# A change to a kernel

A Trainium2 kernel in Tile. Each change is traced through the code before it is run; then its result is given, and at the end why.

## The inputs

From the reference program:

~~~python
D_MODEL = 1024
BATCH = 1
SEQ = 1024
DEPTH = 1
PLE_DIM = 256
ATTN_HEADS = 8
ATTN_KV_HEADS = 2
ATTN_HEAD_DIM = 64
ATTN_GROUPS = ATTN_HEADS // ATTN_KV_HEADS
WINDOW = 128
ATTN_BLOCK = 128
ROPE_THETA = 10000.0
DN_HEADS = 4
DN_HEAD_DIM = 128
DN_CONV = 4
DN_CHUNK = 64
D_FF = 4 * D_MODEL
EPS = 1e-6
ATTN_Q = ATTN_HEADS * ATTN_HEAD_DIM
ATTN_KV = ATTN_KV_HEADS * ATTN_HEAD_DIM
DN_W = DN_HEADS * DN_HEAD_DIM
MIX_WIDTH = ATTN_Q + DN_W
SPLIT_SIZES = (ATTN_Q, ATTN_KV, ATTN_KV, DN_W, DN_W, DN_W, DN_W, DN_HEADS, DN_HEADS)
D_IN = sum(SPLIT_SIZES)
CONV_CH = 3 * DN_W
D_MIX = D_MODEL
POOL_WINDOWS = (2, 4, 8, 16)
POOL_GROUPS = len(POOL_WINDOWS)
POOL_CH = 64
POOL_WIDTH = POOL_GROUPS * POOL_CH
MAX_WIN = max(POOL_WINDOWS)
HGRN_WIDTH = D_MIX - POOL_WIDTH
HGRN_HEAD_DIM = 128
HGRN_HEADS = HGRN_WIDTH // HGRN_HEAD_DIM
CHUNK = 64
D_FF_2 = 4 * D_MODEL
RMS_EPS = 1e-5
IN_WIDTH = POOL_WIDTH + 4 * HGRN_WIDTH
_drawn_inputs = setup_inputs
def setup_inputs(seed=0):
    out = dict(first_inputs(seed))
    for name, value in second_inputs(seed + 1).items():
        if name != "x":
            out[name + "_2"] = value
    return out
def setup_inputs(seed=0):
    import zlib
    import numpy as np
    out = dict(_drawn_inputs(seed))
    spreads = {}
    factors = {'norm_mix': 3.431,
     'dn_norm': 5.731,
     'sinks': 64.0,
     'norm_mlp': 8.507,
     'norm_ple': 200.0,
     'p': 6.068,
     'w_ple_gate': 8.0,
     'w_ple_proj': 6.09}
    for name, (base, spread) in spreads.items():
        noise = np.random.default_rng([zlib.crc32(name.encode()), seed]).standard_normal(out[name].shape)
        drawn = base * np.exp(spread * noise) if base else spread * noise
        out[name] = __import__('jax').numpy.asarray(drawn.astype(out[name].dtype))
    for name, factor in factors.items():
        out[name] = (out[name] * factor).astype(out[name].dtype)
    return out
~~~

## The kernel

This version passes the check below. Parts that the changes do not touch are left out, as marked.

~~~python
import numpy as np
from contextlib import ExitStack
import concourse.bass as bass
import concourse.tile as tile
from concourse import mybir
from concourse._compat import with_exitstack
F32 = mybir.dt.float32
F32R = mybir.dt.float32r
I32 = mybir.dt.int32
ACTF = mybir.ActivationFunctionType
ALU = mybir.AluOpType
AX = mybir.AxisListType
S = 1024
D = 1024
KD = D // 128
H = 512
NC = S // 128
COLS = {}
_n = 0
for _name, _w in [
    ("norm_mix", 8), ("norm_mlp", 8), ("norm_ple", 8), ("norm_final", 8), ("norm_mix_2", 8),
    ("norm_mlp_2", 8), ("final_2", 8), ("conv", 48), ("dn_norm", 1), ("hgrn_g", 6), ("lb", 6),
    ("pool_scale", 2), ("a_log", 4), ("dt_bias", 4), ("sinks", 8), ("pool_inv", 2),
]:
    COLS[_name] = (_n, _n + _w)
    _n += _w
NSMALL = _n
CC = {}
_n = 0
for _name, _w in [
    ("ident", 128), ("ones", 128), ("perm", 128), ("triu", 128), ("slow", 128), ("masks", 7 * 128),
    ("amask", 256), ("sel", 8), ("pool_first", 32),
]:
    CC[_name] = (_n, _n + _w)
    _n += _w
NCONST, NFIRST = _n, 384
TAPS = None
BK = {}
@with_exitstack
def block_kernel(ctx: ExitStack, tc: tile.TileContext, A):
    nc = tc.nc
    V, SC, G, PE = nc.vector, nc.scalar, nc.gpsimd, nc.tensor
    const = ctx.enter_context(tc.tile_pool(name="const", bufs=1))
    pt = ctx.enter_context(tc.tile_pool(name="pt", bufs=2))
    pw = ctx.enter_context(tc.tile_pool(name="pw", bufs=3))
    pu = ctx.enter_context(tc.tile_pool(name="pu", bufs=32))
    ph = ctx.enter_context(tc.tile_pool(name="ph", bufs=1))
    pd = ctx.enter_context(tc.tile_pool(name="pd", bufs=1))
    psm = ctx.enter_context(tc.tile_pool(name="psm", bufs=2, space=bass.MemoryType.PSUM))
    psx = ctx.enter_context(tc.tile_pool(name="psx", bufs=2, space=bass.MemoryType.PSUM))
    dram = ctx.enter_context(tc.tile_pool(name="dram", bufs=1, space=bass.MemoryType.DRAM))
    def tl(pool, tag, bufs, w=H, dt=F32):
        return pool.tile([128, w], dt, tag=tag, name=tag, bufs=bufs)
    def tt(tag):
        return tl(pt, tag, TBUFS[tag])
    def ty(i):
        return tl(ph, f"y{i}", NY[i])
    def tz():
        return tl(ph, "z", NZ)
    def tx():
        return tl(ph, "x", NX, H + 3)
    def td(role, lane, dt=F32):
        return tl(pd, f"{role}{lane}", 2 if role == "tmp" else 1, dt=dt)
    turn = [0, 0, 0]
    def nxt(i, n):
        turn[i] = (turn[i] + 1) % n
        return turn[i]
    def tr(dt=F32):
        i = nxt(0, 24)
        return td(ROLES[i // 3], i % 3, dt)
    def th(h, k):
        i = HTAGS[h][k]
        return tx()[:, 0:H] if i == "x" else tz() if i == "z" else ty(int(i))
    def tu():
        return pu.tile([128, H], F32R, tag="u", name="u")
    def mmps():
        return psm.tile([128, H], F32, tag="m", name="m")
    def axps(lane=None):
        lane = nxt(1, 3) if lane is None else lane
        return psx.tile([128, H], F32, tag=f"x{lane}", name=f"x{lane}")
    def sm(w, tag):
        return tl(pt, tag, 3, w)
    def tap(name, t):
        if TAPS is not None and name in TAPS:
            nc.sync.dma_start(out=TAPS[name], in_=t)
    smalls = const.tile([128, NSMALL], F32, name="smalls")
    nc.scalar.dma_start(out=smalls, in_=A["smalls"])
    consts = [const.tile([128, n], F32, name=f"consts{i}") for i, n in enumerate((NFIRST, NCONST - NFIRST))]
    def small(name, i=0, n=1):
        a = COLS[name][0] + i
        return smalls[:, a:a + n]
    def cst(name):
        a, b = CC[name]
        return consts[0][:, a:b] if b <= NFIRST else consts[1][:, a - NFIRST:b - NFIRST]
    ident, ones, triu, slow = cst("ident"), cst("ones"), cst("triu"), cst("slow")
    def mask(l):
        return cst("masks")[:, l * 128:(l + 1) * 128]
    def b4(ap, n=4):
        return ap.unsqueeze(1).to_broadcast([128, n, 128])
    def g4(t, n=4):
        return t.rearrange("p (a b) -> p a b", a=n)
    def col4(ap3):
        return ap3.to_broadcast([128, ap3.shape[1], 128])
    def odd(t, l, n=1):
        if n == 1:
            return t.rearrange("p (n x b) -> p n x b", x=2, b=1 << l)[:, :, 1]
        return t.rearrange("p (c n x b) -> p c n x b", c=n, x=2, b=1 << l)[:, :, :, 1]
    def odd4(ap, l):
        a = odd(ap, l)
        return a.unsqueeze(1).to_broadcast([128, 4] + list(a.shape[1:]))
    def half4(t, l):
        return t[:, 0:256].rearrange("p (c n b) -> p c n b", c=4, b=1 << l)
    def hs(h):
        return slice(h * H, (h + 1) * H)
    def cs(c):
        return slice(c * 128, (c + 1) * 128)
    def split(src, hi, lo, eng=V):
        SC.copy(hi, src)
        eng.tensor_tensor(lo, src, hi.bitcast(F32), ALU.subtract)
    early = []
    def load_w(src, queue=nc.sync):
        if early and queue is nc.sync:
            return early.pop(0)
        raw = tl(pw, "wr", 2, 1024)[:, :src.shape[-1]]
        queue.dma_start(out=raw, in_=src)
        hi, lo = [tl(pw, t, 3, 1024, F32R)[:, :src.shape[-1]] for t in ("wh", "wl")]
        split(raw, hi, lo)
        return hi, lo
    def acc(ps, w, off, x):
        whi, wlo = w
        for k, (xh, xl) in enumerate(x):
            s = slice(off + k * 128, off + (k + 1) * 128)
            PE.matmul(ps, whi[:, s], xh, start=(k == 0), stop=False)
            PE.matmul(ps, whi[:, s], xl, start=False, stop=False)
            PE.matmul(ps, wlo[:, s], xh, start=False, stop=(k == len(x) - 1))
    def rsqrt(v, r, a):
        V.tensor_scalar(r.bitcast(I32), v.bitcast(I32), 1, None, ALU.arith_shift_right)
        V.tensor_scalar(r.bitcast(I32), r.bitcast(I32), -1.0, float(0x5F3759DF), ALU.mult, ALU.add)
        for _ in range(3):
            V.tensor_tensor(a, r, r, ALU.mult)
            V.scalar_tensor_tensor(a, v, -0.5, a, ALU.mult, ALU.mult)
            V.scalar_tensor_tensor(r, a, 1.5, r, ALU.add, ALU.mult)
        return r
    def rms(x, eps, r=None):
        a = tt("ac")
        SC.activation(a, x[0], ACTF.Square)
        for k in range(1, KD):
            sq = tt("sq")
            if r is not None and k % 2:
                G.tensor_tensor(sq, x[k], x[k], ALU.mult)
            else:
                SC.activation(sq, x[k], ACTF.Square)
            V.tensor_tensor(a, a, sq, ALU.add)
        yield
        ps = axps()
        for c in range(4):
            PE.matmul(ps[:, c:c + 1], a[:, cs(c)], ones[:, 0:1], start=True, stop=True)
        v, r, w = sm(4, "v4"), sm(4, "r4") if r is None else r, sm(4, "a4")
        V.tensor_scalar(v, ps[:, 0:4], 1.0 / D, eps, ALU.mult, ALU.add)
        rsqrt(v, r, w)
        d = tt("ac")
        V.tensor_tensor(g4(d), b4(ident), col4(r.unsqueeze(2)), ALU.mult)
        yield
        ps = axps()
        PE.matmul(ps, ones, d, start=True, stop=True)
        return ps
    def scaled(x, g, r):
        u = []
        for k in range(KD):
            f = tt("f")
            V.scalar_tensor_tensor(f, x[k], g[:, k:k + 1], r, ALU.mult, ALU.mult)
            hi, lo = tu(), tu()
            split(f, hi, lo, G if k % 2 else V)
            u.append((hi, lo))
        return u
    def normed(x, g, eps):
        return scaled(x, g, (yield from rms(x, eps)))
    def proj(u, srcs, evac, halves=(0, 1), head=0, tail=0, between=None, per=1):
        n = len(srcs)
        two = lambda a, b: [range(i, min(i + 2, b)) for i in range(a, b, 2)]
        steps = [(g, (h,)) for h in halves for g in two(0, head)]
        steps += [(g, halves) for g in two(head, n - tail)]
        steps += [(g, (h,)) for h in halves for g in two(n - tail, n)]
        for g, hv in steps:
            ws = [load_w(srcs[i]) for i in g]
            for h in hv:
                for i, w in zip(g, ws):
                    for m in range(per):
                        ps = mmps()
# ... lines 190 to 195 left out
    def run(*tasks):
        for t in tasks:
            for _ in t:
                pass
    def value(task):
        while True:
            try:
                next(task)
            except StopIteration as e:
                return e.value
    beside = []
    def tick():
        for t in beside[:]:
            if next(t, "end") == "end":
                beside.remove(t)
    def aside(task):
        next(task)
        beside.append(task)
    def weave(tasks, fill=None, rate=1.0):
        tasks, live, due = list(tasks), {}, 0.0
# ... lines 216 to 230 left out
    def mix_new(name):
        return {"d": dram.tile([D, S], F32, name=name), "u": {}, "done": set()}
    def mix_out(mix, i, h, f, direct):
        mix["done"].add((h, i))
        if direct:
            hi, lo = tu(), tu()
            split(f, hi, lo)
            mix["u"][h, i] = (hi, lo)
        else:
            nc.sync.dma_start(out=mix["d"][cs(i), hs(h)], in_=f)
    def mix_in(mix, h, rows):
        x = []
        for i in rows:
            if (h, i) not in mix["u"]:
                f = tt("f")
                nc.sync.dma_start(out=f, in_=mix["d"][cs(i), hs(h)])
                hi, lo = tu(), tu()
                split(f, hi, lo)
                mix["u"][h, i] = (hi, lo)
            x.append(mix["u"][h, i])
        return x
    def mixed(mix, h, rows):
        while not all((h, i) in mix["done"] for i in rows):
            yield
    def out_first(mix, rows, W, per, src, dst, *halves):
        n = [0]
        def ev(i, h, ps):
            n[0] += 1
            f = tt(("sq", "ac")[n[0] % 2])
            nc.sync.dma_start(out=f, in_=src[cs(i), hs(h)])
            V.tensor_tensor(f, ps, f, ALU.add)
            nc.sync.dma_start(out=dst[cs(i), hs(h)], in_=f)
        x = {}
        for h in halves:
            yield from mixed(mix, h, rows)
            x[h] = mix_in(mix, h, rows)
        yield from proj(x, W, ev, halves, per=per)
    def out_last(mix, rows, W, per, src, h):
        def ev(i, h, ps):
            x = th(h, i)
            nc.sync.dma_start(out=x, in_=src[cs(i), hs(h)])
            V.tensor_tensor(x, ps, x, ALU.add)
            hh[h][i] = x
        yield from mixed(mix, h, rows)
        yield from proj({h: mix_in(mix, h, rows)}, W, ev, (h,), per=per)
    def head_out(lane, new, o, eps, gcol, gate, mix, i, h, direct, row=None):
        sq = new()
        SC.activation(sq, o, ACTF.Square)
        v, r, a = sm(4, "hv"), sm(4, "hr"), sm(4, "ha")
        V.tensor_reduce(v, g4(sq), AX.X, ALU.add)
        if row is not None:
            V.tensor_tensor(v, v, row, ALU.mult)
# ... lines 283 to 285 left out
        if row is not None:
            V.tensor_tensor(r, r, row, ALU.mult)
        G.tensor_tensor(g4(o), g4(o), col4(r.unsqueeze(2)), ALU.mult)
        yield
        ps = axps(lane)
        for c in range(4):
            PE.transpose(ps[:, cs(c)], o[:, cs(c)], ident)
        f = new()
        V.scalar_tensor_tensor(f, ps, gcol, gate, ALU.mult, ALU.mult)
        mix_out(mix, i, h, f, direct)
    class Parts(list):
        def __init__(self, f):
            self.f, self.task = f, [None, None]
        def __call__(self):
            def go(h):
                self.append((yield from self.f(h)))
            h = self.task.index(None)
            self.task[h] = go(h)
            aside(self.task[h])
        def __getitem__(self, h):
            if len(self) <= h:
                run(*self.task[:h + 1])
            return list.__getitem__(self, h)
    def norm(gname, eps):
        return Parts(lambda h: normed(hh[h], small(gname, 0, KD), eps))
    xs, hm = dram.tile([D, S], F32, name="xs"), dram.tile([D, S], F32, name="hm")
# ... lines 312 to 314 left out
    r8 = const.tile([128, NC], F32, name="r8")
    def start(h):
        for k in range(KD):
            t = th(h, k)
            nc.sync.dma_start(out=t, in_=A["xT"][cs(k), hs(h)])
            xx[h].append(t)
        for k in range(KD):
            hi, lo, g = tu(), tu(), small("norm_mix", k)
            SC.activation(hi, xx[h][k], ACTF.Copy, scale=g)
            V.scalar_tensor_tensor(lo, xx[h][k], g, hi.bitcast(F32), ALU.mult, ALU.subtract)
            xg[h].append((hi, lo))
        Rs[h] = td("b", 1 + h)
        SC.copy(Rs[h], value(rms(xx[h], 1e-6, r8[:, 4 * h:4 * h + 4])))
    early += [load_w(A["w_in"][16 + i], nc.scalar) for i in range(2)]
    nc.scalar.dma_start(out=consts[0], in_=A["consts"][:, 0:NFIRST])
    start(0)
    nc.scalar.dma_start(out=consts[1], in_=A["consts"][:, NFIRST:])
    ba = const.tile([128, 64], F32, name="ba")
    ba3 = ba.rearrange("p (c x) -> p c x", c=NC)
    wba = const.tile([128, 128], F32R, name="wba")
# ... lines 335 to 338 left out
    SC.copy(w3[:, :, 0:8], r3)
    V.tensor_tensor(w3[:, :, 8:16], r3, w3[:, :, 0:8].bitcast(F32), ALU.subtract)
    def gates_in(h):
        ps = mmps()
# ... lines 343 to 348 left out
        for c in range(4):
            PE.matmul(baT[:, c * 8:c * 8 + 8], baF[0:16, cs(c)], cst("sel")[0:16, :], start=True, stop=True)
        V.tensor_tensor(
            ba3[:, 4 * h:4 * h + 4], baT[:, 0:32].rearrange("p (c x) -> p c x", c=4),
            r8[:, 4 * h:4 * h + 4].unsqueeze(2).to_broadcast([128, 4, 8]), ALU.mult,
        )
    def attn_in():
# ... lines 356 to 358 left out
        def rope_in(h):
            for t, n in ((cosT, "cos"), (sinT, "sin")):
                nc.scalar.dma_start(out=t[h], in_=A[n][:, hs(h)])
                G.tensor_tensor(t[h], t[h], Rs[h], ALU.mult)
        def ev(i, h, ps):
# ... lines 364 to 367 left out
            if i < 5:
                PE.matmul(pp, cst("perm"), x, start=True, stop=True)
                t = tt("r")
                V.tensor_tensor(t, pp, sinT[h], ALU.mult)
                G.tensor_tensor(x, x, cosT[h], ALU.mult)
                G.tensor_tensor(d, x, t, ALU.add)
            else:
                for c in range(4):
                    PE.transpose(pp[:, cs(c)], x[:, cs(c)], ident)
                V.tensor_tensor(g4(d), g4(pp), col4(r8[:, 4 * h:4 * h + 4].unsqueeze(2)), ALU.mult)
        rope_in(0)
        t = proj(xg, [A["w_in"][16 + i] for i in range(6)], ev, head=6)
        for i in range(XB):
            next(t)
        start(1)
        rope_in(1)
        for i in range(6 - XB):
            next(t)
        gates_in(0)
        u[0] = scaled(xx[0], small("norm_mix", 0, KD), Rs[0])
        run(t)
        gates_in(1)
        u[1] = scaled(xx[1], small("norm_mix", 0, KD), Rs[1])
        return dst[:4], dst[4], dst[5]
    qkv = attn_in()
    def c3(name, w=32):
        t = const.tile([128, w], F32, name=name)
        return t, t.rearrange("p (c x) -> p c x", x=4)
    beta, beta3 = c3("beta")
    tmp, tmp3 = c3("tmp")
    SC.activation(beta3, ba3[:, :, 0:4], ACTF.Sigmoid)
    xa, xa3 = c3("xa")
    V.tensor_tensor(xa3, ba3[:, :, 4:8], small("dt_bias", 0, 4).unsqueeze(1).to_broadcast([128, NC, 4]), ALU.add)
    ea = const.tile([128, 4], F32, name="ea")
    SC.activation(ea, small("a_log", 0, 4), ACTF.Exp)
    SC.activation(tmp, xa, ACTF.Abs)
    SC.activation(tmp, tmp, ACTF.Exp, scale=-1.0)
    zz, _ = c3("zz")
    V.tensor_scalar(zz, tmp, 2.0, None, ALU.add)
    V.reciprocal(zz, zz)
    V.tensor_tensor(zz, zz, tmp, ALU.mult)
    z2, _ = c3("z2")
    V.tensor_tensor(z2, zz, zz, ALU.mult)
    V.tensor_scalar(tmp, z2, 1.0 / 17, 1.0 / 15, ALU.mult, ALU.add)
    for i in (13, 11, 9, 7, 5, 3, 1):
        V.tensor_tensor(tmp, tmp, z2, ALU.mult)
        V.tensor_scalar(tmp, tmp, 1.0 / i, None, ALU.add)
    V.scalar_tensor_tensor(tmp, tmp, 2.0, zz, ALU.mult, ALU.mult)
    V.scalar_tensor_tensor(tmp, xa, 0.0, tmp, ALU.max, ALU.add)
    gg, gg3 = c3("gg")
    V.tensor_tensor(gg3, tmp3, ea.unsqueeze(1).to_broadcast([128, NC, 4]), ALU.mult)
    V.tensor_scalar(gg, gg, -1.0, None, ALU.mult)
    ps = axps()
    PE.matmul(ps[:, 0:32], triu, gg, start=True, stop=True)
    PE.matmul(ps[:, 32:64], slow, gg, start=True, stop=True)
    PE.matmul(ps[:, 64:96], ones, gg, start=True, stop=True)
    dec, dec3 = c3("dec", 96)
    SC.activation(dec, ps[:, 0:96], ACTF.Exp)
    eG3, ekd3, dl3 = dec3[:, 0:8], dec3[:, 8:16], dec3[:, 16:24]
    neg, neg3 = c3("neg")
    V.tensor_scalar(neg, dec[:, 0:32], -1.0, None, ALU.mult)
    tap("gg", gg)
    tap("beta", beta)
    def attn(lane, qr, kr, vT, n, kv):
        blocks = [n] if n == 0 else [n - 1, n]
        nb = len(blocks)
        w = nb * 128
        r = slice(kv * 64, kv * 64 + 64)
        am = cst("amask")[:, 256 - w:256].unsqueeze(1).to_broadcast([128, 2, w])
        po = axps(lane)
        for jj in range(2):
            ps = axps(lane)
            p3 = ps[:, :2 * w].rearrange("p (j k) -> p j k", j=2)
            for i in range(2):
                q = qr[2 * jj + i][n // 4][r, cs(n % 4)]
                if n % 4 == 0:
                    for b, m in enumerate(blocks):
                        PE.matmul(p3[:, i, cs(b)], q, kr[m // 4][r, cs(m % 4)], start=True, stop=True)
                else:
                    PE.matmul(p3[:, i], q, kr[n // 4][r, (n % 4 - 1) * 128:(n % 4 + 1) * 128], start=True, stop=True)
            e = td("ab"[jj], lane)
            e3 = e[:, :2 * w].rearrange("p (j k) -> p j k", j=2)
            V.tensor_tensor(e3, p3, am, ALU.add)
            yield
            m, nm, den, s2 = sm(2, "am"), sm(2, "an"), sm(2, "ad"), sm(2, "as")
            sk = small("sinks", kv * 4 + 2 * jj, 2)
            V.tensor_reduce(m, e3, AX.X, ALU.max)
            V.tensor_tensor(m, m, sk, ALU.max)
            V.tensor_scalar(nm, m, -1.0, None, ALU.mult)
            for i in range(2):
                SC.activation(e3[:, i], e3[:, i], ACTF.Exp, bias=nm[:, i:i + 1], accum_out=s2[:, i:i + 1])
            V.tensor_tensor(den, sk, m, ALU.subtract)
            SC.activation(den, den, ACTF.Exp)
            V.tensor_tensor(den, den, s2, ALU.add)
# ... lines 462 to 466 left out
            for q in range(nb):
                for i in range(2):
                    PE.transpose(pp[:, cs(2 * q + i)], e3[:, i, cs(q)], ident)
            pT = td("tmp", lane)
            SC.copy(pT[:, :2 * w], pp[:, :2 * w])
            yield
            for q, m in enumerate(blocks):
                b = (m % 4) * 128 + kv * 64
                PE.matmul(po[r, jj * 256:jj * 256 + 256], vT[m // 4][:, b:b + 64],
# ... lines 476 to 483 left out
    tails = const.tile([128, 36], F32, name="tails")
    V.memset(tails, 0.0)
    def delta_in(j, h):
        y = []
        z = tz()
        def ev(i, h, ps):
# ... lines 490 to 502 left out
            for s in (1, 2, 3):
                V.scalar_tensor_tensor(t, x[:, 3 - s:3 - s + H], cw(3 - s), t, ALU.mult, ALU.add)
            r = tt("r")
            SC.activation(r, t, ACTF.Sigmoid)
            G.tensor_tensor(t, t, r, ALU.mult)
            y.append(t)
        return (y, z), proj(u, [A["w_in"][4 * j + i] for i in range(4)], ev, (h,))
    states = {}
    def delta(lane, j, h, y, z):
# ... lines 512 to 519 left out
        ps = axps(lane)
        for i in range(2):
            sq = td("tmp", lane)
            SC.activation(sq, y[i], ACTF.Square)
            for c in range(4):
                PE.matmul(ps[:, 4 * i + c:4 * i + c + 1], sq[:, cs(c)], ones[:, 0:1], start=True, stop=True)
        n2, rn, w8 = sm(8, "n2"), sm(8, "rn"), sm(8, "w8")
        V.tensor_scalar(n2, ps[:, 0:8], 1e-6, None, ALU.add)
        rsqrt(n2, rn, w8)
        kn, bb, qs = sm(4, "kn"), sm(4, "bb"), sm(4, "qs")
        V.tensor_tensor(kn, n2[:, 4:8], rn[:, 4:8], ALU.mult)
        V.tensor_tensor(bb, rn[:, 4:8], rn[:, 4:8], ALU.mult)
        V.tensor_tensor(bb, bb, flat(beta3), ALU.mult)
        V.tensor_scalar(qs, rn[:, 0:4], 128.0 ** -0.5, None, ALU.mult)
        gt = td("tmp", lane)
        G.tensor_tensor(g4(gt), b4(triu), col4(sl(gg3)), ALU.mult)
        ps = axps(lane)
        PE.matmul(ps, slow, gt, start=True, stop=True)
        dT = td("a", lane)
        SC.activation(dT, ps, ACTF.Exp)
        G.tensor_tensor(g4(dT), g4(dT), b4(triu), ALU.mult)
        yield
        ps = axps(lane)
        for c in range(4):
            PE.matmul(ps[:, cs(c)], kF[:, cs(c)], kF[:, cs(c)], start=True, stop=True)
        U = td("b", lane)
# ... lines 546 to 548 left out
        ps = axps(lane)
# ... lines 550 to 554 left out
        ps = axps(lane)
        for c in range(4):
            PE.transpose(ps[:, cs(c)], U[:, cs(c)], ident)
        L = td("c", lane)
        SC.copy(L, ps)
        X = td("d", lane)
# ... lines 561 to 563 left out
        for l in range(1, 5):
# ... lines 565 to 567 left out
            Y, T = td("a", lane), td("b", lane)
# ... lines 569 to 576 left out
        for l in range(5, 7):
# ... lines 578 to 580 left out
            Y, T = td("a", lane), td("b", lane)
# ... lines 582 to 602 left out
        ps = axps(lane)
# ... lines 604 to 609 left out
        ps = axps(lane)
        for c in range(4):
            PE.transpose(ps[:, cs(c)], vF[:, cs(c)], ident)
        vr = td("tmp", lane)
        V.tensor_tensor(g4(vr), g4(ps), col4(kn.unsqueeze(2)), ALU.mult)
        ps = axps(lane)
        for c in range(4):
# ... lines 617 to 620 left out
        ps = axps(lane)
        for c in range(4):
            PE.matmul(ps[:, cs(c)], X[:, cs(c)], vr[:, cs(c)], start=True, stop=True)
        un = td("g", lane)
        V.tensor_tensor(g4(un), g4(ps), col4(bb.unsqueeze(2)), ALU.mult)
        st = states.get(j)
        c1 = 1 if st is None else 0
        pq = axps(lane)
        for c in range(4):
# ... lines 630 to 637 left out
            if st is None:
                st = tl(ph, f"S{j}", 1, 128)
                SC.copy(st, pk[:, 0:128])
            else:
# ... lines 642 to 650 left out
        r = slice(c1 * 128, H)
        V.tensor_tensor(g4(o[:, r], 4 - c1), g4(pq[:, r], 4 - c1), col4(eG3[:, c0 + c1:c0 + 4, j:j + 1]), ALU.mult)
        V.tensor_tensor(o[:, r], o[:, r], po[:, r], ALU.add)
        yield from head_out(lane, lambda: td("tmp", lane), o, 1e-6, small("dn_norm"), z, mix, 4 + j, h, h == 1 or j >= 2, qs)
    i_ = {}
    def delta_ins(*jh):
        for j, h in jh:
            x, t = delta_in(j, h)
            yield from t
            i_[j, h] = x
    def after(fill, key, make):
        def task(lane):
            while key not in i_:
                next(fill, None)
            yield from make(lane, *i_.pop(key))
        return task
    run(delta_ins((0, 0)))
# ... lines 668 to 672 left out
    def fills():
        yield from delta_ins(*order[3:])
        yield from out_first(mix, range(4), wa, 2, A["xT"], hm, 0, 1)
        yield from out_last(mix, range(4, 8), wb, 2, hm, 0)
        un()
    fill = fills()
    weave([after(fill, jh, lambda lane, *x, jh=jh: delta(lane, *jh, *x)) for jh in order], fill, R1)
    run(out_last(mix, range(4, 8), wb, 2, hm, 1))
    un()
    def taph(name):
        for h in range(2):
            for k in range(KD):
                tap(f"{name}{h}{k}", hh[h][k])
    def mlp(u, up, dn, between, before=None):
        for g in range(8):
            hid = [[], []]
            def ev(i, h, ps):
                hi, lo = tr(F32R), tr(F32R)
                hid[h].append((hi, lo))
                r = tt("r")
                SC.activation(r, ps, ACTF.Relu)
                V.tensor_tensor(r, r, r, ALU.mult)
                split(r, hi, lo)
            run(proj(u, [up[4 * g + i] for i in range(4)], ev, head=UP_HEAD if g == 0 else 0))
            both = [((p,), (0, 1)) for p in range(2)]
# ... lines 698 to 717 left out
    def ple_in():
        def part(src):
            raw, hi, lo = ty(2), tr(F32R), tr(F32R)
            nc.sync.dma_start(out=raw, in_=src)
            split(raw, hi, lo)
            return hi, lo
        for h in range(2):
            pp_[h] += [part(A["pT"][cs(k), hs(h)]) for k in range(2)]
            wp.extend(part(A["w_proj"][2 * h + i]) for i in range(2))
    ug = norm("norm_ple", 1e-6)
    mlp(un, A["w_up"], A["w_down"], ug, ple_in)
    ug()
    taph("h2_")
    def ple_ev(i, h, ps):
        r = tt("r")
        SC.activation(r, ps, ACTF.Sigmoid)
        p2_ = axps()
        acc(p2_, wp[i // 2], (i % 2) * 256, pp_[h])
        V.tensor_tensor(r, r, p2_, ALU.mult)
        G.tensor_tensor(hh[h][i], hh[h][i], r, ALU.add)
    gfm = const.tile([128, KD], F32, name="gfm")
    V.tensor_tensor(gfm, small("norm_final", 0, KD), small("norm_mix_2", 0, KD), ALU.mult)
    g2 = const.tile([128, KD], F32, name="g2")
    V.tensor_tensor(g2, small("norm_final", 0, KD), small("norm_final", 0, KD), ALU.mult)
    v, rr, vw = [const.tile([128, 16], F32, name=f"ms{i}") for i in range(3)]
    def spread(r):
        d = tt("ac")
        V.tensor_tensor(g4(d), b4(ident), col4(r.unsqueeze(2)), ALU.mult)
        yield
        p = axps()
        PE.matmul(p, ones, d, start=True, stop=True)
        return p
    def norms(h):
        sums = [tt("ac"), tt("ac")]
        for k in range(KD):
            sq = tt("sq")
            SC.activation(sq, hh[h][k], ACTF.Square)
            for i, a in enumerate(sums):
                g = g2[:, k:k + 1] if i else 1.0
                if k:
                    V.scalar_tensor_tensor(a, sq, g, a, ALU.mult, ALU.add)
                else:
                    V.tensor_scalar(a, sq, g, None, ALU.mult)
        yield
        ps = axps()
        for i, a in enumerate(sums):
            for c in range(4):
                PE.matmul(ps[:, 4 * i + c:4 * i + c + 1], a[:, cs(c)], ones[:, 0:1], start=True, stop=True)
        v1, v2 = v[:, 8 + 4 * h:12 + 4 * h], v[:, 4 * h:4 * h + 4]
        V.tensor_scalar(v1, ps[:, 0:4], 1.0 / D, 1e-6, ALU.mult, ALU.add)
        V.tensor_scalar(v2, ps[:, 4:8], 1.0 / D, None, ALU.mult)
        V.scalar_tensor_tensor(v2, v1, 1e-5, v2, ALU.mult, ALU.add)
        now = slice(4, 16) if h else slice(0, 4)
        rsqrt(v[:, now], rr[:, now], vw[:, now])
        return scaled(hh[h], gfm, (yield from spread(rr[:, 4 * h:4 * h + 4])))
    def keep():
        for h in range(2):
            r = yield from spread(rr[:, 8 + 4 * h:12 + 4 * h])
            for k in range(KD):
                V.scalar_tensor_tensor(hh[h][k], hh[h][k], small("norm_final", k), r, ALU.mult, ALU.mult)
                nc.scalar.dma_start(out=xs[cs(k), hs(h)], in_=hh[h][k])
                if k % KEEP == KEEP - 1:
                    yield
# ... lines 781 to 783 left out
    lbs = const.tile([128, 6], F32, name="lbs")
    lbm = const.tile([128, 6], F32, name="lbm")
    V.tensor_tensor(lbm, small("lb", 0, 6), small("lb", 0, 6), ALU.subtract)
    SC.activation(lbm, lbm, ACTF.Exp)
    V.reciprocal(lbs, lbm)
    V.tensor_tensor(lbm, lbm, lbs, ALU.mult)
    V.tensor_tensor(lbs, lbm, lbm, ALU.subtract)
    V.tensor_scalar(lbm, lbs, -1.0, 1.0, ALU.mult, ALU.add)
    mix = mix_new("mix2")
    wbd = ty(2)[:, 0:256]
    nc.scalar.dma_start(out=wbd, in_=A["pool_w"])
    def pool_in():
        x = [[tr(), tr()], [tr(), tr()]]
        def ev(i, h, ps):
            SC.copy(x[i][h], ps)
        return x, ev
    def pool_mix(lane, x):
        def add(s, h, w, r=slice(0, 128)):
            o = ty(nxt(2, 3))
            (G if h else V).tensor_tensor(o[r, w:], s[h][r, w:], s[h][r, :H - w], ALU.add)
            if h:
                G.tensor_tensor(o[r, 0:w], s[1][r, 0:w], s[0][r, H - w:], ALU.add)
            else:
                G.tensor_copy(o[r, 0:w], s[0][r, 0:w])
            return o
        for i in range(2):
# ... lines 810 to 814 left out
            for h in range(2):
                t = add(s, h, 8 if i else 2, slice(64, 128))
                SC.copy(t[0:64, :], s[h][0:64, :])
                o.append(t)
                f = 0 if h else 16
                V.scalar_tensor_tensor(t[:, f:], t[:, f:], small("pool_inv", i), x[i][h][:, f:], ALU.mult, ALU.subtract)
                if f:
                    V.tensor_tensor(t[:, 0:f], t[:, 0:f], cst("pool_first")[:, i * 16:(i + 1) * 16], ALU.mult)
                    V.tensor_tensor(t[:, 0:f], t[:, 0:f], x[i][h][:, 0:f], ALU.subtract)
            for h in range(2):
                yield
# ... lines 826 to 830 left out
    def hgrn_in(j):
        t = [[tr() for _ in range(4)] + [tz()] for _ in range(2)]
        def ev(i, h, ps):
# ... lines 834 to 839 left out
            elif i == 2:
                e = ty(0)
                SC.copy(e, ps)
                pp = axps()
                for c in range(4):
                    PE.transpose(pp[:, cs(c)], e[:, cs(c)], ident)
                SC.copy(vT, pp)
            else:
                d = g if i else q
                SC.activation(d, ps, ACTF.Sigmoid)
                V.tensor_tensor(d, ps, d, ALU.mult)
        return t, ev
    states2 = {}
    def hgrn(lane, j, h, q, f, k, vT, g, direct):
        sc = tx()[:, 0:H]
        ps = axps(lane)
        for c in range(4):
            PE.matmul(ps[:, cs(c)], k[:, cs(c)], q[:, cs(c)], start=True, stop=True)
        V.tensor_tensor(g4(sc), g4(ps), b4(ident), ALU.mult)
        yield
        V.tensor_tensor(q, q, f, ALU.mult)
        for l in range(7):
            b = 1 << l
            ps = axps(lane)
            if l < TOP2:
                for c in range(4):
                    PE.matmul(ps[:, c * 64:c * 64 + 64], k[:, cs(c)], odd(q[:, cs(c)], l), start=True, stop=True)
                V.copy_predicated(odd(sc, l, 4), odd4(mask(l).bitcast(I32), l), half4(ps, l))
            else:
                at = [(slice(i, i + b), slice(i + b, i + 2 * b)) for i in range(0, 128, 2 * b)]
                for e, o in at:
                    for c in range(4):
                        PE.matmul(ps[e, c * b:c * b + b], g4(k)[:, c, e], g4(q)[:, c, o], start=True, stop=True)
                    SC.copy(g4(sc)[e, :, o], ps[e, :4 * b].rearrange("p (c n) -> p c n", c=4))
            yield
            nb = H // (2 * b)
            q4, k4, f4 = [t.rearrange("p (n x b) -> p n x b", x=2, b=b) for t in (q, k, f)]
            t0, t1 = f4[:, :, 0, b - 1:b], f4[:, :, 1, b - 1:b]
            V.tensor_tensor(q4[:, :, 1], q4[:, :, 1], t0.to_broadcast([128, nb, b]), ALU.mult)
            G.tensor_tensor(k4[:, :, 0], k4[:, :, 0], t1.to_broadcast([128, nb, b]), ALU.mult)
            G.tensor_tensor(t1, t0, t1, ALU.mult)
        ps = axps(lane)
        for c in range(4):
            PE.transpose(ps[:, cs(c)], k[:, cs(c)], ident)
        kT = ty(lane)
        SC.copy(kT, ps)
        yield
        pk = axps(lane)
        for c in range(4):
            PE.matmul(pk[:, cs(c)], kT[:, cs(c)], vT[:, cs(c)], start=True, stop=True)
        states, st, S4 = [], states2.get(j), ty(lane)
        for c in range(4):
            states.append(st)
            new = S4[:, cs(c)]
            if st is None:
# ... lines 895 to 901 left out
        for c in range(4):
            PE.matmul(po[:, cs(c)], sc[:, cs(c)], vT[:, cs(c)], start=True, stop=states[c] is None)
            if states[c] is not None:
                PE.matmul(po[:, cs(c)], q[:, cs(c)], states[c], start=False, stop=True)
        o = ty(lane)
        SC.copy(o, po)
        yield from head_out(lane, lambda: ty(lane), o, 1e-5, small("hgrn_g", j), g, mix, 2 + j, h, direct)
    i_ = {}
    def ins(pool, *js, head=0):
# ... lines 911 to 924 left out
    for _ in t:
# ... lines 926 to 931 left out
    def fills2():
        for j in range(1, 6):
            yield from ins(False, j)
            done.add(j)
        yield from out_first(mix, range(6), wa, 1, xs, hm, 0, 1)
    done = {0}
    def task2(lane, j, h):
        while j not in done:
            next(fill, None)
        yield from hgrn(lane, j, h, *i_.pop((j, h)), j >= 4)
    fill = fills2()
    tasks = [lambda lane, j=j, h=h: task2(lane, j, h) for j in range(6) for h in range(2)]
    tasks.insert(POOL_AT, lambda lane: pool_mix(lane, *i_.pop("pool")))
    weave(tasks, fill, R5)
    run(out_last(mix, range(6, 8), wb, 4, hm, 0))
    un()
    run(out_last(mix, range(6, 8), wb, 4, hm, 1))
    un()
    taph("h5_")
    def final(h):
        r = yield from rms(hh[h], 1e-5)
        for k in range(KD):
            t = hh[h][k]
            V.scalar_tensor_tensor(t, t, small("final_2", k), r, ALU.mult, ALU.mult)
            (nc.sync, nc.scalar)[k % 2 if h else 0].dma_start(out=A["out"][cs(k), hs(h)], in_=t)
    mlp(un, A["w_up_2"], A["w_down_2"], lambda: aside(final(0)))
    run(final(1))
    taph("h6_")
NX, NY, NZ = 3, (4, 3, 3), 4
HTAGS = "xxx0z121", "000zzz21"
XB = 5
TOP2 = 5
ROLES = ("a", "b", "c", "d", "e", "g", "tmp", "tmp")
R5, R1 = 0.6, 0.35
POOL_AT = 2
KEEP = 2
RA = 0.1
WO_TAIL, UP_HEAD, GATE_HEAD, GATE_TAIL, IN2_HEAD = 4, 4, 4, 4, 6
TBUFS = {"sq": 2, "ac": 2, "r": 2, "f": 2}
def _consts():
    c = np.zeros((128, NCONST), np.float32)
    i = np.arange(128)
    def put(name, v):
        c[: v.shape[0], CC[name][0]:CC[name][0] + v.shape[1]] = v
    put("ident", np.eye(128))
    put("ones", np.ones((128, 128)))
    put("triu", i[:, None] <= i[None, :])
    put("slow", i[:, None] > i[None, :])
    put("perm", (i[:, None] ^ 32) == i[None, :])
    ms = []
    for l in range(7):
        b = 1 << l
        same = (i[:, None] // (2 * b)) == (i[None, :] // (2 * b))
        ms.append(same & ((i[:, None] // b) % 2 == 0) & ((i[None, :] // b) % 2 == 1))
    put("masks", np.concatenate(ms, 1))
    prev = np.where(i[None, :] > i[:, None], 0.0, -1e30)
    cur = np.where(i[None, :] <= i[:, None], 0.0, -1e30)
    put("amask", np.concatenate([prev, cur], 1))
    put("sel", (np.arange(16)[:, None] % 8) == np.arange(8)[None, :])
    first = np.zeros((128, 32))
    for t in range(2):
        for half in range(2):
            win = (2, 4, 8, 16)[2 * t + half]
            first[half * 64:half * 64 + 64, t * 16:(t + 1) * 16] = 1.0 / np.minimum(np.arange(16) + 1, win)
    put("pool_first", first)
    return c
def _rope():
    inv = (1.0 / (np.float32(10000.0) ** (np.arange(32, dtype=np.float32) * np.float32(2.0 / 64)))).astype(np.float32)
    ang = (np.arange(S, dtype=np.float32)[:, None] * inv[None, :]).astype(np.float32).astype(np.float64)
    cos, sin = np.cos(ang).T.astype(np.float32), np.sin(ang).T.astype(np.float32)
    return np.concatenate([cos] * 4, 0), np.concatenate([-sin, sin] * 2, 0)
def _pack(w):
    k, n = w.shape
    return w.reshape(k // 128, 128, n // 128, 128).transpose(2, 1, 0, 3).reshape(n // 128, 128, k)
def _pack_part(w, per):
    k, n = w.shape
    w = w.reshape(k // 128, 128, n // 128 // per, per, 128).transpose(2, 1, 3, 0, 4)
    return w.reshape(n // 128 // per, 128, per * k)
def _pack_down(w):
    return w.reshape(8, 4, 128, 4, 2, 128).transpose(0, 3, 2, 4, 1, 5).reshape(32, 128, 1024)
def _cols(v):
    return v.reshape(-1, 128).T
def _arrays(x, p, norm_mix, w_in, conv_w, a_log, dt_bias, dn_norm, sinks, w_o, norm_mlp, w_up, w_down,
# ... lines 1015 to 1027 left out
    cols += [k, v]
    a["w_in"] = _pack(np.concatenate(cols, 1))
    a["w_ba"] = w[:, 2816:2824].reshape(8, 128, 8).transpose(1, 0, 2).reshape(128, 64)
    wo = w_o[0]
    rows = []
    for j in range(4):
        rows += [wo[j * 64:(j + 1) * 64], wo[(4 + j) * 64:(5 + j) * 64]]
    a["w_o"] = np.concatenate([_pack_part(t, 2) for t in (np.concatenate(rows, 0), wo[512:])], 0)
    a["w_up"], a["w_down"] = _pack(w_up[0]), _pack_down(w_down[0])
    a["w_gate"] = _pack(w_ple_gate[0])
# ... lines 1038 to 1040 left out
    for j in range(6):
        cols += [w2[:, 256 + 768 * i + 128 * j:256 + 768 * i + 128 * (j + 1)] for i in range(4)]
    a["w_in_2"] = _pack(np.concatenate(cols, 1))
    a["w_out_2a"], a["w_out_2b"] = _pack_part(w_out_2[0][:768], 1), _pack_part(w_out_2[0][768:], 4)
    a["w_up_2"], a["w_down_2"] = _pack(w_up_2[0]), _pack_down(w_down_2[0])
    bd = np.zeros((128, 256), np.float32)
    for t in range(2):
        for half in range(2):
# ... lines 1049 to 1051 left out
    conv = conv_w[0].reshape(4, 12, 128).transpose(2, 1, 0).reshape(128, 48)
    rep = lambda t: np.broadcast_to(t.reshape(1, -1), (128, t.size))
    inv = np.zeros((128, 2), np.float32)
    inv[:64, 0], inv[64:, 0], inv[:64, 1], inv[64:, 1] = 1 / 2, 1 / 4, 1 / 8, 1 / 16
    a["smalls"] = np.concatenate([
        _cols(norm_mix[0]), _cols(norm_mlp[0]), _cols(norm_ple[0]), _cols(norm_final), _cols(norm_mix_g_2[0]),
        _cols(norm_mlp_g_2[0]), _cols(final_norm_g_2), conv, _cols(dn_norm[0]), _cols(hgrn_norm_g_2[0]),
# ... lines 1059 to 1061 left out
    a["cos"], a["sin"] = _rope()
    return {n: np.ascontiguousarray(t, dtype=np.float32) for n, t in a.items()}
def kernel(**inputs):
    import concourse.bacc as bacc
    from concourse.bass_utils import run_bass_kernel_spmd
    arrays = _arrays(**{n: np.asarray(v) for n, v in inputs.items()})
    nc = bacc.Bacc("TRN2", target_bir_lowering=False, num_devices=1)
    aps = {n: nc.dram_tensor(f"in_{n}", a.shape, F32, kind="ExternalInput").ap() for n, a in arrays.items()}
    aps["out"] = nc.dram_tensor("out_0", (D, S), F32, kind="ExternalOutput").ap()
    with tile.TileContext(nc) as tc:
        block_kernel(tc, aps)
    r = run_bass_kernel_spmd(nc, [{f"in_{n}": a for n, a in arrays.items()}], core_ids=[0])
    return np.ascontiguousarray(r.results[0]["out_0"].T).reshape(1, S, D)
~~~

## The check

Each version is built for the chip and then run in the instruction-level simulator with its race detector on. The run must end, and the outputs must be finite and agree with the reference within bounds. A version can fail by a data race, a semaphore race, a deadlock, NaN or inf, wrong values, a read of memory that it has not written, or a refusal by the build. The simulator fills memory that was never written with NaN and refuses most reads of bytes that still belong to an earlier tile. Tile gives a tile its slot at its first write; tiles of one tag take their slots in the order in which the code first writes them, while other ready work may be reordered; a deadlock over slots is found when the kernel is built.

## Change 1, to the kernel above

~~~diff
--- before.py
+++ after.py
@@ -28,12 +28,12 @@
 CC = {}
 _n = 0
 for _name, _w in [
-    ("ident", 128), ("ones", 128), ("perm", 128), ("triu", 128), ("slow", 128), ("masks", 7 * 128),
+    ("ident", 128), ("perm", 128), ("triu", 128), ("slow", 128), ("masks", 7 * 128),
     ("amask", 256), ("sel", 8), ("pool_first", 32),
 ]:
     CC[_name] = (_n, _n + _w)
     _n += _w
-NCONST, NFIRST = _n, 384
+NCONST, NFIRST = _n, 256
 TAPS = None
 BK = {}
 @with_exitstack
@@ -51,8 +51,8 @@
     dram = ctx.enter_context(tc.tile_pool(name="dram", bufs=1, space=bass.MemoryType.DRAM))
     def tl(pool, tag, bufs, w=H, dt=F32):
         return pool.tile([128, w], dt, tag=tag, name=tag, bufs=bufs)
-    def tt(tag):
-        return tl(pt, tag, TBUFS[tag])
+    def tt(tag, dt=F32):
+        return tl(pt, tag, TBUFS[tag], dt=dt)
     def ty(i):
         return tl(ph, f"y{i}", NY[i])
     def tz():
@@ -78,8 +78,8 @@
     def axps(lane=None):
         lane = nxt(1, 3) if lane is None else lane
         return psx.tile([128, H], F32, tag=f"x{lane}", name=f"x{lane}")
-    def sm(w, tag):
-        return tl(pt, tag, 3, w)
+    def sm(w, tag, dt=F32):
+        return tl(pt, tag, 3, w, dt)
     def tap(name, t):
         if TAPS is not None and name in TAPS:
             nc.sync.dma_start(out=TAPS[name], in_=t)
@@ -92,7 +92,10 @@
     def cst(name):
         a, b = CC[name]
         return consts[0][:, a:b] if b <= NFIRST else consts[1][:, a - NFIRST:b - NFIRST]
-    ident, ones, triu, slow = cst("ident"), cst("ones"), cst("triu"), cst("slow")
+    ident, triu, slow = cst("ident"), cst("triu"), cst("slow")
+    ones_r = const.tile([128, 128], F32R, name="ones")
+    V.memset(ones_r.bitcast(F32), 1.0)
+    ones = ones_r.bitcast(F32)
     def mask(l):
         return cst("masks")[:, l * 128:(l + 1) * 128]
     def b4(ap, n=4):
@@ -158,11 +161,19 @@
         v, r, w = sm(4, "v4"), sm(4, "r4") if r is None else r, sm(4, "a4")
         V.tensor_scalar(v, ps[:, 0:4], 1.0 / D, eps, ALU.mult, ALU.add)
         rsqrt(v, r, w)
-        d = tt("ac")
-        V.tensor_tensor(g4(d), b4(ident), col4(r.unsqueeze(2)), ALU.mult)
+        return (yield from spread(r))
+    def spread(r):
+        hi, lo = sm(4, "rh", F32R), sm(4, "rl")
+        V.tensor_copy(hi, r)
+        V.tensor_tensor(lo, r, hi.bitcast(F32), ALU.subtract)
+        parts = []
+        for x in (hi.bitcast(F32), lo):
+            parts.append(tt("ac", F32R))
+            V.tensor_tensor(g4(parts[-1]), b4(ident), col4(x.unsqueeze(2)), ALU.mult)
         yield
         ps = axps()
-        PE.matmul(ps, ones, d, start=True, stop=True)
+        for i, x in enumerate(parts):
+            PE.matmul(ps, ones_r, x, start=(i == 0), stop=(i == 1))
         return ps
     def scaled(x, g, r):
         u = []
@@ -394,19 +405,20 @@
         t = const.tile([128, w], F32, name=name)
         return t, t.rearrange("p (c x) -> p c x", x=4)
     beta, beta3 = c3("beta")
+    gg, gg3 = c3("gg")
+    neg, neg3 = c3("neg")
+    dec, dec3 = c3("dec", 96)
     tmp, tmp3 = c3("tmp")
     SC.activation(beta3, ba3[:, :, 0:4], ACTF.Sigmoid)
-    xa, xa3 = c3("xa")
+    xa, xa3, zz, z2 = dec[:, 0:32], dec3[:, 0:8], gg, neg
     V.tensor_tensor(xa3, ba3[:, :, 4:8], small("dt_bias", 0, 4).unsqueeze(1).to_broadcast([128, NC, 4]), ALU.add)
     ea = const.tile([128, 4], F32, name="ea")
     SC.activation(ea, small("a_log", 0, 4), ACTF.Exp)
     SC.activation(tmp, xa, ACTF.Abs)
     SC.activation(tmp, tmp, ACTF.Exp, scale=-1.0)
-    zz, _ = c3("zz")
     V.tensor_scalar(zz, tmp, 2.0, None, ALU.add)
     V.reciprocal(zz, zz)
     V.tensor_tensor(zz, zz, tmp, ALU.mult)
-    z2, _ = c3("z2")
     V.tensor_tensor(z2, zz, zz, ALU.mult)
     V.tensor_scalar(tmp, z2, 1.0 / 17, 1.0 / 15, ALU.mult, ALU.add)
     for i in (13, 11, 9, 7, 5, 3, 1):
@@ -414,17 +426,14 @@
         V.tensor_scalar(tmp, tmp, 1.0 / i, None, ALU.add)
     V.scalar_tensor_tensor(tmp, tmp, 2.0, zz, ALU.mult, ALU.mult)
     V.scalar_tensor_tensor(tmp, xa, 0.0, tmp, ALU.max, ALU.add)
-    gg, gg3 = c3("gg")
     V.tensor_tensor(gg3, tmp3, ea.unsqueeze(1).to_broadcast([128, NC, 4]), ALU.mult)
     V.tensor_scalar(gg, gg, -1.0, None, ALU.mult)
     ps = axps()
     PE.matmul(ps[:, 0:32], triu, gg, start=True, stop=True)
     PE.matmul(ps[:, 32:64], slow, gg, start=True, stop=True)
     PE.matmul(ps[:, 64:96], ones, gg, start=True, stop=True)
-    dec, dec3 = c3("dec", 96)
     SC.activation(dec, ps[:, 0:96], ACTF.Exp)
     eG3, ekd3, dl3 = dec3[:, 0:8], dec3[:, 8:16], dec3[:, 16:24]
-    neg, neg3 = c3("neg")
     V.tensor_scalar(neg, dec[:, 0:32], -1.0, None, ALU.mult)
     tap("gg", gg)
     tap("beta", beta)
@@ -740,13 +749,6 @@
     g2 = const.tile([128, KD], F32, name="g2")
     V.tensor_tensor(g2, small("norm_final", 0, KD), small("norm_final", 0, KD), ALU.mult)
     v, rr, vw = [const.tile([128, 16], F32, name=f"ms{i}") for i in range(3)]
-    def spread(r):
-        d = tt("ac")
-        V.tensor_tensor(g4(d), b4(ident), col4(r.unsqueeze(2)), ALU.mult)
-        yield
-        p = axps()
-        PE.matmul(p, ones, d, start=True, stop=True)
-        return p
     def norms(h):
         sums = [tt("ac"), tt("ac")]
         for k in range(KD):
@@ -861,7 +863,13 @@
         for l in range(7):
             b = 1 << l
             ps = axps(lane)
-            if l < TOP2:
+            if l == 0:
+                p = tt("r")[:, 0:256]
+                pairs = [t.rearrange("p (n x) -> p n x", x=2) for t in (q, k)]
+                V.tensor_tensor(p, pairs[0][:, :, 1], pairs[1][:, :, 0], ALU.mult)
+                PE.matmul(ps[:, 0:256], ones, p, start=True, stop=True)
+                V.copy_predicated(odd(sc, l, 4), odd4(mask(l).bitcast(I32), l), half4(ps, l))
+            elif l < TOP2:
                 for c in range(4):
                     PE.matmul(ps[:, c * 64:c * 64 + 64], k[:, cs(c)], odd(q[:, cs(c)], l), start=True, stop=True)
                 V.copy_predicated(odd(sc, l, 4), odd4(mask(l).bitcast(I32), l), half4(ps, l))
@@ -962,7 +970,7 @@
 XB = 5
 TOP2 = 5
 ROLES = ("a", "b", "c", "d", "e", "g", "tmp", "tmp")
-R5, R1 = 0.6, 0.35
+R5, R1 = 0.7, 0.35
 POOL_AT = 2
 KEEP = 2
 RA = 0.1
@@ -974,7 +982,6 @@
     def put(name, v):
         c[: v.shape[0], CC[name][0]:CC[name][0] + v.shape[1]] = v
     put("ident", np.eye(128))
-    put("ones", np.ones((128, 128)))
     put("triu", i[:, None] <= i[None, :])
     put("slow", i[:, None] > i[None, :])
     put("perm", (i[:, None] ^ 32) == i[None, :])
~~~

### Trace

1. Hunks in order.
 - `CC` drops `ones`; `NFIRST` goes from 384 to 256.
 - `tt` and `sm` gain a dtype.
 - `ones_r` is a new F32R const tile, memset through a float32 bitcast; `ones` is its F32 view.
 - `rms` ends in a shared `spread`, which makes `rh` and `rl` (tag bufs 3) and two `ac` tiles (bufs 2), then two accumulating matmuls into one bank.
 - The gate block uses `dec[:, 0:32]`, `gg` and `neg` as `xa`, `zz` and `z2`.
 - The old `spread` goes.
 - `hgrn` level 0 uses an `r` tile and one matmul against `ones`.
 - `R5` becomes 0.7; `put("ones")` goes.

2. Constant layout. The columns are now `ident` 0:128, `perm` 128:256, `triu` 256:384. `cst("perm")` has b = 256 <= 256, so it reads `consts[0]`, loaded by `A["consts"][:, 0:NFIRST]`. `triu` reads `consts[1][:, 0:128]`, loaded from column 256 on. `consts[1]` keeps its width. No printed line calls `cst("ones")` any more; `put` would fail on a missing key, and its call is gone.

3. Who writes `ones` before the first read? `V.memset(ones_r.bitcast(F32), 1.0)` is traced before `start(0)`, and its dependency is on the same tile. The value 1.0 survives any fp32r rounding. Every float32 use takes the bitcast view, the new use takes `ones_r`. Could the build object that an F32R operand had a float32 writer? The other F32R operands in print are written through F32R outputs (`SC.copy(hi, src)`), so this form is new here. The Trainium skill does not say that such a check exists, and the bytes are valid; a small residue of doubt stays.

4. `spread` arithmetic. `hi` is r rounded, `lo` is r minus `hi`. The first diagonal holds `hi` exactly; the second rounds `lo`, a relative error far below that of `hi` alone. Both operands of each matmul are F32R, [128,128] by [128,512], one 2 KiB bank. Flags: i=0 has start, i=1 has stop. The skill's PSUM page says that a first matmul clears the bits and later ones accumulate where set; no other write falls in this bank between them, since the tile owns it. Shapes: `x.unsqueeze(2)` is [128,4,1], broadcast to [128,4,128], and `g4(parts[-1])` matches. `rsqrt` writes `r` before the copy reads it; `spread` is a later local of the same function, bound before `start(0)` runs.

5. Slots of `ac`. Does the second part make a cycle? In one `rms`: `a` takes slot 0, part 0 slot 1, part 1 waits for `a`. `a` is last read by the four column matmuls, traced before the parts. No cycle. In `norms`, both `sums` are read by eight matmuls before the parts, so both slots free.

6. Slots with two tasks in flight. Take task 0 and task 1 both at their first yield, holding a0 and a1. Ticking in list order gives columns 0, parts 0, columns 1, parts 1, M0, M1. Part 1 of task 0 can take a1's slot once columns 1 has released it. Columns 1 needs only a1 and an `x` bank; `axps()` rotates over three tags, so it does not stand behind M0 in its tag. Parts 1 then wait for M0, which is free to run. If `__getitem__` drains task 0 first, M0 takes the next tag and columns 1 the one after it, again a different tag. Tighter than before, where a single `d` fitted in a0's slot, but the traced orders finish.

7. Can a third user stand between the parts and M? `out_first` takes `ac` on alternate calls. In `fills` it ends before `out_last(..., 0)` and `un()`. In `fills2` it comes after five `ins` calls; `keep` holds parts only up to the next tick, and its M depends on no later `ac` tile. Even an `out_first` tile waiting for those parts reads the `m` bank, not an `x` bank that M needs. The tick placement inside `proj` and the start of `keep` are left out and are not guessed.

8. Gate block. `xa` lives in `dec[:, 0:32]`: written by the `dt_bias` add, last read by `V.scalar_tensor_tensor(tmp, xa, 0.0, ...)`; `dec` is overwritten by the later Exp. `zz` in `gg`: last read by the `2.0 * zz` line, and then `gg3` is written. `z2` in `neg`: last read in the i=1 trip; `neg` is written after `dec`. All three aliases are whole tiles or slices of one tile, so tracked accesses order them. `dec3[:, 0:8]` is [128,8,4], equal to `ba3[:, :, 4:8]`.

9. `hgrn` level 0. Before: ps[m, 64c+n] is the dot of key column m of chunk c with query column 2n+1. The level-0 mask keeps only row m even with column m+1, hence m=2n. After: p[d, 64c+n] = q[d, odd] * k[d, even]; `ones` sums over d and puts the sum on every row. At c=0, n=0 the row-0 value is k0·q1; at c=1, n=5 the pair is columns 138 and 139; the last, n=255, is 510 and 511. `half4(ps, 0)` reads columns 0:256, all written. The `q *= f` line precedes it, and the level update of `q` and `k` comes after, as before. Float32 views serve both operands.

10. Slot of `r` there. p is written, then read at once with no yield, so its release needs only one matmul into the lane's own bank. `odd4(mask(l))` is unchanged. VectorE inputs all start at partition 0, so the two-input quadrant warning is not met.

11. Space. `ones` leaves `consts[0]` and returns at the same 512 bytes; three 32-column tiles go (384 bytes), six four-column tiles come. Growth is nil or negative.

12. `R5` 0.7 makes the fill run further ahead. `tr` has 24 slots, eight per `ins` call of the fill; `z` has four, two per `ins`. Whether a running-ahead projection can block an `x` bank depends on `weave` and `ins`, which are left out; no printed line shows a cycle.

13. Weighing: no fault follows from the printed lines. The riskiest new access is the pair of `ac` parts held over a yield, closed by the column matmuls that free `a` and by the three-way turn in `axps`. Behind it come the float32 memset under an F32R operand and the new fill rate. The forecast is a pass.

Verdict before the run: it passes the check (chance of passing: 74 in 100).

### Result

The version passed the check.

## Why change 1 passed

A near version was refused by the build:

~~~text
AssertionError: memset: ap has dtype dt.float32r, which MEMSET cannot write (the compiler back end fails NEFF generation with NCC_IXCG864, an ISA check); memset a float32 bitcast of the access pattern instead, ap.bitcast(dt.float32), which fills it with the constant's float32 bits (a float32r matmul truncates the low 12 mantissa bits of whatever the tile holds)
  line 1079, in kernel: block_kernel(tc, aps)
  line 97, in block_kernel: V.memset(ones_r, 1.0)
~~~

From that version to this one:

~~~diff
--- before.py
+++ after.py
@@ -95,5 +95,5 @@
     ident, triu, slow = cst("ident"), cst("triu"), cst("slow")
     ones_r = const.tile([128, 128], F32R, name="ones")
-    V.memset(ones_r, 1.0)
+    V.memset(ones_r.bitcast(F32), 1.0)
     ones = ones_r.bitcast(F32)
     def mask(l):
~~~

The place closest to a break is the new `ones_r` tile. It is declared `F32R` so that `PE.matmul(ps, ones_r, x, ...)` in `spread` has two float32r operands, yet a memset has to fill it. The line that keeps it right is `V.memset(ones_r.bitcast(F32), 1.0)`. The near version wrote `V.memset(ones_r, 1.0)`, and the build stopped at that line: MEMSET cannot write dtype float32r, and the compiler back end would fail with NCC_IXCG864. That one line is the whole difference. The deciding rule comes from the message, not from a skill page. The message also says that a float32r matmul truncates the low 12 mantissa bits of what the tile holds; 1.0 has a zero mantissa, so it loses nothing.

The value being spread does need care. `V.tensor_copy(hi, r)` and the subtraction into `lo` carry r in two parts, and `start=(i == 0)`, `stop=(i == 1)` add both in one bank. The skill's PSUM page supports this: the first matmul clears the bits and overwrites, the second accumulates. The float32 users, among them the level 0 matmul in `hgrn`, read the view `ones = ones_r.bitcast(F32)`. A chip run is not run.

The trace in hindsight. The forecast was right. Step 3 decided it: it picked out the bitcast memset and found 1.0 exact in float32r. It asked only whether a float32 writer might be refused; the message shows a refusal on the other side, of a memset typed float32r. The result settles that doubt for this memset, and for the build and simulator also the two `ac` parts of steps 5 to 7 and the fill rate of step 12. Steps 7 and 12 rested partly on the left-out lines of `proj`, `weave` and `ins`, and said so. The counts hold: `triu` at 256:384, eight column matmuls in `norms`, pair 138 and 139, 24 `tr` turns.

To carry over. When a constant tile becomes float32r so that it can feed a float32r matmul, check the dtype under which its memset writes it: the build refuses float32r there and takes a float32 bitcast. Then check that the constant survives the loss of the low 12 mantissa bits.
